# A change to a kernel

A Trainium2 kernel in raw Bass. Each change is traced through the code before it is run; then its result is given, and at the end why.

## The inputs

From the reference program:

~~~python
D_MODEL = 2048
BATCH = 1
SEQ = 256
DEPTH = 2
N_A_LAYERS = DEPTH // 2
N_B_LAYERS = DEPTH - N_A_LAYERS
SSM_WIDTH = D_MODEL // 2
SSM_GROUP = 16
SSM_GROUPS = SSM_WIDTH // SSM_GROUP
SSM_STATE = 64
DT_MIN = 0.001
DT_MAX = 0.1
N_HEADS = 16
HEAD_DIM = 128
N_KV_HEADS = 4
HEADS_PER_KV = N_HEADS // N_KV_HEADS
ATTN_WIDTH = N_HEADS * HEAD_DIM
KV_WIDTH = N_KV_HEADS * HEAD_DIM
N_BRANCH = 3
CMP_BLOCK = 32
CMP_STRIDE = 16
SEL_BLOCK = 64
N_SELECT = 16
WINDOW = 512
Q_BLOCK = 64
B_IN_WIDTH = ATTN_WIDTH * (1 + N_BRANCH) + N_BRANCH * N_HEADS
LN_EPS = 1e-5
DEEPNORM_ALPHA = (2 * DEPTH) ** 0.25
DEEPNORM_BETA = (8 * DEPTH) ** -0.25
MASK_VALUE = -1e30
FORCE_SCORE = 1e6
DEPTH_2 = 1
EPS = 1e-6
CHUNK = 64
A_HEADS = 8
A_DK = 128
A_DV = 128
A_WIDTH = A_HEADS * A_DV
B_QK_HEADS = 4
B_V_HEADS = 8
B_DK = 128
B_DV = 128
B_WIDTH = B_V_HEADS * B_DV
CONV = 4
B_CONV_CH = 2 * B_QK_HEADS * B_DK + B_WIDTH
MIX_WIDTH = A_WIDTH + B_WIDTH
P_HEADS = 8
N_KEYS = 128
P_DKEY = 256
def setup_inputs(seed=0):
    out = dict(first_inputs(seed))
    for name, value in second_inputs(seed + 1).items():
        if name != "x":
            out[name + "_2"] = value
    return out
def setup_inputs(seed=0):
    import zlib
    import numpy as np
    out = dict(_drawn_inputs(seed))
    spreads = {}
    factors = {'a_lam_re': 64.0,
     'a_lam_im': 29.016,
     'a_log_dt': 31.488,
     'a_b_re': 34.808,
     'a_b_im': 36.864,
     'a_c_re': 34.184,
     'a_c_im': 34.304,
     'a_b_glu': 61.037,
     'cmp_pos_k': 64.0,
     'cmp_pos_v': 8.0,
     'hgrn_norm_g_2': 57.886,
     'gdn_norm_g_2': 58.392,
     'final_norm_g_2': 24.596,
     'ffn_norm_g_2': 19.873}
    for name, (base, spread) in spreads.items():
        noise = np.random.default_rng([zlib.crc32(name.encode()), seed]).standard_normal(out[name].shape)
        drawn = base * np.exp(spread * noise) if base else spread * noise
        out[name] = jnp.asarray(drawn.astype(out[name].dtype))
    for name, factor in factors.items():
        out[name] = (out[name] * factor).astype(out[name].dtype)
    return out
~~~

## The kernel

This version passes the check below. Parts that the changes do not touch are left out, as marked.

~~~python
import itertools
from contextlib import ExitStack
import numpy as np
import concourse.bass as bass
from concourse import mybir
F32 = mybir.dt.float32
F32R = mybir.dt.float32r
BF16 = mybir.dt.bfloat16
U32 = mybir.dt.uint32
ALU = mybir.AluOpType
ACT = mybir.ActivationFunctionType
AX = mybir.AxisListType
P = 128
T = 256
TT = T // P
# ... lines 16 to 21 left out
BANKS = 3
BANK = 512
# ... lines 24 to 28 left out
NCMP, CSTRIDE, CBLOCK = (T - 32) // 16 + 1, 16, 32
# ... lines 30 to 37 left out
BVH, BQH = 8, 4
# ... lines 39 to 79 left out
    def __call__(self, ins, sem=None):
        sem = self.own if sem is None else sem
# ... lines 82 to 85 left out
class Kernel:
    def __init__(self, nc, ctx, ins, out):
        self.nc, self.ctx, self.ins, self.out, self.part = nc, ctx, ins, out, []
        self.mem = ctx.enter_context(nc.sbuf_tensor("mem", [P, MEM], F32))
        self.rounded = ctx.enter_context(nc.sbuf_tensor("rounded", [P, ROUNDED], F32R))
        self.ps = ctx.enter_context(nc.psum_tensor("ps", [P, 8, BANK], F32))
# ... lines 92 to 95 left out
        self.bank_free = self.sem("bank_free")
# ... lines 97 to 103 left out
    def sem(self, name):
        handle = self.nc.alloc_semaphore(name)
        self.part.append(handle)
        return handle
# ... lines 108 to 131 left out
    def stream(self, sp, upto, ahead=RAW):
        upto = min(PIECES * upto + ahead, PIECES * AT_EXPERTS + RAW)
        while self.issued < upto:
# ... lines 135 to 138 left out
            src = self.ins[name]
# ... lines 140 to 148 left out
            else:
                if i >= RAW:
                    sp.wait_ge(self.low_done, i - RAW + 1)
                sp.dma_start(self.raw(i % RAW), src[i + shift]).then_inc(self.landed[i % RAW], 16)
# ... lines 153 to 174 left out
        for n, (i, half, kk) in enumerate(KINDS[part % 2]):
# ... lines 176 to 187 left out
    def piece(self, pe, c, act, kind):
        t, part = divmod(c, PIECES)
        if part == 0:
            pe.wait_ge(self.bank_free, t + 1)
        pe.wait_ge(self.low_done, c + 1)
        self.piece_products(c, part, t % BANKS, act, kind).then_inc(self.multiplied, 1)
    def multiply(self, pe, first, n, act, kind, ready=None):
        def body(t, j, g):
            bank = (first + j) % BANKS
            pe.wait_ge(self.bank_free, g * BANKS + (first + j + 1))
# ... lines 198 to 204 left out
    def split_and_drain(self, eng, first, n, split, emit=None):
# ... lines 206 to 208 left out
        def drain(t, j, g):
            if emit:
                eng.wait_ge(self.multiplied, g * PIECES * BANKS + PIECES * (first + j + 1))
                emit((first + j) % BANKS, t).then_inc(self.bank_free, 1)
# ... lines 213 to 219 left out
        for tt in range(TT):
# ... lines 221 to 227 left out
        tt, c = divmod(b, 4)
# ... lines 229 to 231 left out
    def copy_turned(self, act, dst, full, high, tile):
        for b in range(8):
            act.wait_ge(full, b + 1)
            self.nc.scalar.copy(self.turned_bank(dst[0], b), self.bank(b, tile)).then_inc(high, 1)
# ... lines 236 to 240 left out
        for tt in range(TT):
# ... lines 242 to 253 left out
class Residual:
    def __init__(self, k, first, n, act, x, scale, dst, stats, loads):
        self.k, self.first, self.n, self.act, self.x, self.scale, self.dst = k, first, n, act, x, scale, dst
# ... lines 257 to 261 left out
    def drained(self, j):
        return self.first + j + 1 + BANKS
    def fetch(self, sp, upto):
        for i, (to, name, layer) in enumerate(self.loads):
            self.k.stream(sp, self.first + 2 + 2 * i, ahead=0)
            src = self.k.ins[name]
            sp.dma_start(to, src if layer is None else src[layer]).then_inc(self.rows_in, 16)
# ... lines 269 to 281 left out
    def high(self, act):
        k, n = self.k, self.n
        a = k.stepper(act, k.astep)
        def squares(j):
            act.wait_ge(k.bank_free, self.drained(j))
# ... lines 287 to 300 left out
    def low(self, dve):
# ... lines 302 to 305 left out
        for j in range(n + 1):
# ... lines 307 to 309 left out
            if j:
                t = self.first + j - 1
                dve.wait_ge(k.multiplied, PIECES * (t + 1))
                k.nc.vector.scalar_tensor_tensor(
                    out=rows(self.dst, j - 1), in0=rows(self.x, j - 1), scalar=self.scale,
                    in1=k.ps[:, t % BANKS, :].rearrange("p (a n) -> p a n", a=TT), op0=ALU.mult,
                    op1=ALU.add).then_inc(k.bank_free, 1)
                if self.scale != 1.0:
                    dve.wait_ge(k.bank_free, self.drained(j - 1))
# ... lines 319 to 324 left out
STEP = 4
# ... lines 326 to 331 left out
def s5_mixer(k):
    nc, ps, ins = k.nc, k.ps, k.ins
# ... lines 334 to 357 left out
    rows, dst = k.at(8192, 4096), k.at(12288, 4096)
# ... lines 359 to 362 left out
    half = lambda a, h: a[:, 1024 * h:1024 * h + 1024]
    x_in = [k.sem(f"x_landed_{n}") for n in range(PIECES)]
    x_high, x_low = k.sem("x_high"), k.sem("x_low")
    loaded, consts, bc_in, skip_in = (k.sem(n) for n in "s5_params consts_landed s5_matrices s5_channels".split())
# ... lines 367 to 374 left out
    powers, turned, b_copied, c_powers = (k.sem(n) for n in "b_powers b_turned b_copied c_powers".split())
# ... lines 376 to 382 left out
    S_BANK, Y_BANK = (4, 0), (4, 6)
# ... lines 384 to 387 left out
    with nc.Block() as block:
# ... lines 389 to 401 left out
        def _(act):
# ... lines 403 to 422 left out
            def make_dense(out, src, sem):
# ... lines 424 to 451 left out
            for t in range(N_A_IN):
# ... lines 453 to 458 left out
                dst, src = uz[:, t * BANK:(t + 1) * BANK], ps[:, t % BANKS, :]
                if t < N_A_IN // 2:
                    dst = dst.rearrange("p (b l n) -> p b l n", b=2, l=STEP)
                    src = src.rearrange("p (b n l) -> p b l n", b=2, l=STEP)
                nc.scalar.copy(dst, src).then_inc(k.bank_free, 1)
# ... lines 464 to 472 left out
            nc.scalar.copy(mz[:, :, 0:1], zero.unsqueeze(1).to_broadcast([P, 32, 1])).then_inc(decay_wide, 1)
# ... lines 474 to 479 left out
            for h in range(2):
                for s in range(4):
                    rows = slice(32 * s, 32 * s + 32)
                    dst = mats[h].rearrange("p (n c) -> p n c", c=P)[rows, :, 32 * s:32 * s + 32]
                    src = ps[rows, 2 + h, :].rearrange("p (n c) -> p n c", c=32)
                    nc.scalar.copy(dst, src).then_inc(m_copied, 1)
# ... lines 486 to 496 left out
            for h in range(2):
                act.wait_ge(y_sum, 2 * h + 2)
                for n in range(2):
                    j = 4 * h + 2 * n
                    dst = gel[:, j * T:(j + 2) * T].rearrange("p (b n l) -> p b l n", b=2, l=STEP)
                    src = ps[:, Y_BANK[h] + n, :].rearrange("p (b l n) -> p b l n", b=2, l=STEP)
                    nc.scalar.activation(dst, src, ACT.Gelu_apprx_tanh).then_inc(gelu_done, 1)
# ... lines 504 to 507 left out
            for n in range(N_GLU):
# ... lines 509 to 511 left out
                for sub in range(4):
# ... lines 513 to 516 left out
                    last.then_inc(k.bank_free if sub == 3 else sig_done, 1)
# ... lines 518 to 523 left out
        def _(pe):
            def turn(l):
                src = (bb, b2)[min(l, 1)]
# ... lines 527 to 584 left out
            def gated_pieces(first, n, parts, low, glu):
                for t in range(first, first + n):
                    pe.wait_ge(k.bank_free, t + 1)
# ... lines 588 to 612 left out
            pe.wait_ge(k.bank_free, AT_A_IN + 6 + BANKS)
            kernels()
            pe.wait_ge(k.bank_free, AT_A_IN + N_A_IN + BANKS)
# ... lines 616 to 630 left out
        def _(dve):
# ... lines 632 to 635 left out
            tt, ts_, stt = nc.vector.tensor_tensor, nc.vector.tensor_scalar, nc.vector.scalar_tensor_tensor
# ... lines 637 to 797 left out
            for h in range(2):
                dve.wait_ge(sig_done, 3 * h + 3)
                dve.wait_ge(k.bank_free, AT_GLU + h + 1 + BANKS)
# ... lines 801 to 805 left out
            for n in range(N_A_OUT):
# ... lines 807 to 810 left out
                for tt_ in range(TT):
# ... lines 812 to 816 left out
                    else:
                        last.then_inc(k.bank_free, 1)
                dve.wait_ge(k.bank_free, t + 1 + BANKS)
# ... lines 820 to 826 left out
ATT_SRC, GATE_LOW, ATT_OUT, OUTS = ATT + 1024, ATT + 4992, ATT + 3776, 7
# ... lines 828 to 836 left out
    for tt in range(TT):
# ... lines 838 to 843 left out
def attention(k):
    nc, ps = k.nc, k.ps
# ... lines 846 to 856 left out
    src = [k.at(ATT_SRC + CBLOCK * n_cmp * i, CBLOCK * n_cmp) for i in range(2)]
# ... lines 858 to 868 left out
    w_in, w_high, w_low, g_sum, g_done = (k.sem("gate_" + n) for n in "weights w_high w_low sum done".split())
    k_in, v_in, small_in, src_ready, hid_sum, hid_out, out_sum, c_out = (k.sem("cmp_" + n) for n in (
        "k_weights v_weights small_weights raised hidden_sum hidden_gelu sum copied").split())
    (masks, c_scores, c_raised, c_exp, c_norm, s_ready, m_ready, e_ready, turned, c_turned, pt_ready, ct_ready, o_ready,
     o_read, z_ready, y_ready, full, split) = (k.sem("att_" + n) for n in (
# ... lines 874 to 876 left out
    var, root, normed, h_full, h_high, h_low = (k.sem("ln1_" + n) for n in "var root rows turned high low".split())
    def drained(s):
        return AT_KV + s + 1 + BANKS
# ... lines 880 to 882 left out
        tt, h = STEPS[i]
# ... lines 884 to 894 left out
    with nc.Block() as block:
# ... lines 896 to 905 left out
        def _(pe):
            at = [0]
            def upto(p):
                for n in range(at[0], min(p, n_pieces)):
                    if n < PIECES:
                        pe.wait_ge(h_low, TT * (n + 1))
                    k.piece(pe, first + n, hT, kind(n))
                at[0] = max(at[0], p)
# ... lines 914 to 984 left out
            for j in range(HEADS // 2):
                upto(AT_CSCORES + PIECES * j)
                pe.wait_ge(c_out, 2)
                pe.wait_ge(k.bank_free, drained(N_KV + j))
# ... lines 989 to 1025 left out
        def _(act):
            a = k.stepper(act, k.astep)
            at = [0]
            def drain(s):
# ... lines 1030 to 1035 left out
                nc.scalar.copy(k.at(to, BANK), ps[:, (AT_KV + s) % BANKS, :]).then_inc(k.bank_free, 1)
            def upto(p):
                for n in range(at[0], min(p + HIGH_AHEAD, n_pieces)):
                    k.high(act, first + n)
                    if n >= PIECES + HIGH_AHEAD and (n - HIGH_AHEAD) % PIECES == 0:
                        drain((n - HIGH_AHEAD) // PIECES - 1)
                at[0] = max(at[0], min(p + HIGH_AHEAD, n_pieces))
# ... lines 1043 to 1070 left out
            def silu(m, b0, b1):
                act.wait_ge(k.bank_free, drained(N_KV + 8 + 3 * m + b1 - 1))
# ... lines 1073 to 1080 left out
            for p in range(1, AT_STEP[0]):
                upto(p)
                if p in AT_W1:
                    i, c = w1_parts[AT_W1.index(p)]
# ... lines 1085 to 1099 left out
            for p in range(AT_STEP[0], n_pieces + 1):
# ... lines 1101 to 1106 left out
                if p - 2 in AT_STEP:
                    exps(AT_STEP.index(p - 2))
                if p - 4 in AT_STEP:
                    copy(AT_STEP.index(p - 4))
                if p - 8 in AT_STEP:
                    scale(AT_STEP.index(p - 8))
                if p in AT_Z:
                    silu(AT_Z.index(p), 0, 3)
# ... lines 1115 to 1117 left out
            def y_high(j):
                act.wait_ge(full, j + 1)
                act.wait_ge(k.multiplied, first + n_pieces - 3 + j // 2)
                nc.scalar.copy(mh[:, j * BANK:(j + 1) * BANK], ps[:, Y_BANKS[j], :]).then_inc(split, 1)
# ... lines 1122 to 1130 left out
        def _(dve):
# ... lines 1132 to 1134 left out
            def upto(p):
                for n in range(at[0], min(p + LOW_AHEAD, n_pieces)):
                    k.low(dve, first + n)
                at[0] = max(at[0], min(p + LOW_AHEAD, n_pieces))
            def raise_source(i):
                dve.wait_ge(small_in, 64)
                dve.wait_ge(k.bank_free, drained(2 * i + 1))
                tiles = kv[:, 2 * i * BANK:(2 * i + 2) * BANK].rearrange("p (h t) -> p h t", t=T)
                places = src[i].rearrange("p (l h b) -> p l h b", l=CBLOCK, h=KVH)
                for h in range(KVH):
                    for half in range(2):
                        ls = slice(16 * half, 16 * half + 16)
                        blocks = tiles[:, h, 16 * half:16 * half + CSTRIDE * NCMP].rearrange("p (b l) -> p l b", l=CSTRIDE)
                        ins = tt_(places[:, ls, h, :], blocks,
                                  pos[i][:, ls].unsqueeze(2).to_broadcast([P, CSTRIDE, NCMP]), ALU.add)
                ins.then_inc(src_ready, 1)
            def raise_scores(tt):
# ... lines 1152 to 1154 left out
                v(tt_(c3, ps[:, 6 + tt, 0:240].rearrange("p (h n) -> p h n", n=NCMP),
                      cadd[:, tt * 16:tt * 16 + 15].unsqueeze(1).to_broadcast([P, HEADS, NCMP]), ALU.add))
                v(nc.vector.tensor_reduce(mx, c3, AX.X, ALU.max))
                v(tt_(c3, c3, mx.unsqueeze(2).to_broadcast([P, HEADS, NCMP]), ALU.subtract), c_raised)
            def normalise(tt):
# ... lines 1160 to 1162 left out
                v(tt_(c3, c3, cmul[:, tt * 16:tt * 16 + 15].unsqueeze(1).to_broadcast([P, HEADS, NCMP]), ALU.mult))
# ... lines 1164 to 1231 left out
            for p in range(AT_STEP[0] + 2, n_pieces):
                upto(p)
                if p - 2 in AT_STEP:
                    maxes(AT_STEP.index(p - 2))
                if p == AT_STEP[0] + 3:
                    normalise(1)
                if p - 5 in AT_STEP:
                    copy(AT_STEP.index(p - 5))
                if p in AT_GATED:
                    i = AT_GATED.index(p)
# ... lines 1242 to 1246 left out
            def y_low(j):
                dve.wait_ge(split, j + 1)
# ... lines 1249 to 1260 left out
    s5_mixer(k)
    attention(k)
BDK = 128
MIX_LOW, H3 = 32768, 34816
FFN_G, FFN_ST, FIN_SQ = 4096, 6144, 6656
# ... lines 1266 to 1272 stand in the diff
XN_LOW = 36896
KA, EN, ZB, ZA, HB, KTOK, HG_ST, HG_ATT, RESET, QA = (14336, 16384, 18432, 20480, 22528, 24576, 26624, 28672, 30720, 32768)
TRIU, TRIU_S, TRIL, TRIL_S, LEVELS = 0, P, 2 * P, 3 * P, 4 * P
# ... lines 1276 to 1282 stand in the diff
AT_MIX = PIECES * N_IN2 - 2
def second_mixers(k):
    nc, ps = k.nc, k.ps
    xT = k.split_x(XN_LOW)
    pre, h2, xn = k.at(18432, 4096), k.at(H2, 4096), k.at(8192, 4096)
    moments = k.at(LN2_ST + 96, 32)
    row_sums, msq, rms_roots, rms_rs = (moments[:, 16 + 2 * i:18 + 2 * i] for i in range(4))
    ln_var, ln_root, h2_ready, rows_summed, msq_ready, rms_root, normed_x, x_full, x_high, x_low = (k.sem("ln2_" + n) for n in (
        "var root rows sums means rms_root rms_rows turned high low").split())
    first, n_pieces = PIECES * AT_IN2, PIECES * N_IN2
    w, ba, parts = k.at(W_BETA, KC * 16), k.at(BA, 32), k.split_small(BETA_LOW, KC * 16)
    src, qkv, tok, cw = k.at(PRB, 4096), k.at(QKV, 4096), k.at(TOK, 4096), k.at(GDN_SMALL, 64)
    qkt, xt, nm, am = k.at(QKT, 2048), k.at(QKT, 2048), k.at(NM, 2048), k.at(AM, 2048)
    cm, um, tm, qm = k.at(CM, 2048), k.at(UM, 2048), k.at(TM, 2048), [k.at(QM, 1024), k.at(SQ, 1024)]
    sm = k.at(GDN_SMALL + 64, 512)
    rows = sm[:, 0:16]
    small = {name: sm[:, 16 + 16 * i:32 + 16 * i] for i, name in enumerate(
        "beta x relu low ex g gc ekd egc bg ss rs root na".split())}
    masks = k.at(MASKS, 11 * P)
    levels = masks[:, LEVELS:]
    kd, vn, state, r, oq = qm[0], qm[1], k.at(CM, 1024), k.at(CM + 1024, 1024), k.at(NM, 1024)
# ... lines 1304 to 1307 left out
    half = lambda a, f: a[:, f * 1024:(f + 1) * 1024]
# ... lines 1309 to 1312 left out
    spread = lambda name, tt: small[name][:, tt * 8:tt * 8 + 8].unsqueeze(2).to_broadcast([P, BVH, P])
# ... lines 1314 to 1323 left out
    mixT = mh, ml = k.split_x(MIX_LOW)
    w_in, w_high, w_low, b_sum, ba_ready, conv_in, masks_in, row_in, lb_in, gains_in = (k.sem("mx_" + n) for n in (
        "beta_weights beta_w_high beta_w_low beta_sum beta_copied conv_weights masks rows lower_bounds gains").split())
    conv, conv_pool, silu, turned, copied = (k.sem("cv_" + n) for n in
                                             "convolved convolved_on_pool silu turned copied".split())
    (beta_done, soft_in, soft_exp, soft_add, soft_ln, a_exp, ss_in, ss_root, normed, qk_turned, qk_copied, gc_in, gc_sum,
# ... lines 1330 to 1337 stand in the diff
    (lb_exp, sig, f_ready, logged, centred, exps, scaled, kturned, kt_ready, att_ready, att_masked, ds_ready,
     ho_ready, hs_ready, fac_in, ho_copied) = (k.sem("hg_" + n) for n in (
         "lb_ready sigmoids f_ready log_f centred exps scaled turned k_tokens att_ready att_masked ds_ready "
         "out_ready state_ready fac_in out_copied").split())
    squared, mean, root, gated, full, split = (k.sem("gn_" + n) for n in
                                               "squares means roots gated mix_turned mix_high".split())
    def drained(s):
        return AT_IN2 + s + 1 + BANKS
# ... lines 1346 to 1351 left out
    with nc.Block() as block:
        @block.sync
        def _(sp):
            sp.dma_start(w, k.ins["w_beta"]).then_inc(w_in, 16)
            sp.dma_start(cw, k.ins["conv_w"]).then_inc(conv_in, 16)
# ... lines 1357 to 1365 left out
        def _(pe):
            at = [0]
            def upto(p):
                for n in range(at[0], p):
                    if n < PIECES:
                        pe.wait_ge(x_low, TT * (n + 1))
                    k.piece(pe, first + n, xT, kind(n))
                at[0] = max(at[0], p)
            def turn(n):
                b, tt = divmod(n, 2)
                bank = 4 + n if n < 4 else 3
                pe.wait_ge(silu, 4 * b + 4)
                if n < 4:
# ... lines 1379 to 1389 stand in the diff
                                          stop=True)
                return mm
            block_of = lambda b, n: ps[:, b + n // 4, (n % 4) * P:(n % 4) * P + P]
            head = lambda a, h: a[:, h * P:(h + 1) * P]
            k.turn_rows(pe, xn, normed_x, x_full, AT_IN2)
            upto(AT_BETA)
# ... lines 1396 to 1407 left out
            for n in range(4):
                upto(AT_TURN[n])
# ... lines 1410 to 1412 left out
            pe.wait_ge(copied, 4)
            for n in range(4):
                for j in range(2):
                    for tt in range(TT):
                        c = 2 * n + j
                        mm = nc.tensor.transpose(ps[:, 4 + n, j * T + tt * P:j * T + tt * P + P],
                                                 tok[:, tt * D + c * P:tt * D + c * P + P], k.ident)
                mm.then_inc(qk_turned, 1)
            upto(AT_KK)
# ... lines 1422 to 1439 stand in the diff
            upto(AT_TURN[5])
            turn(5)
            for lv in range(1, NL):
                for f in range(2):
                    p = AT_LEVELS + 4 * (lv - 1) + 2 * f
                    upto(p)
                    pe.wait_ge(u_done, 2 * lv + f)
                    pe.wait_ge(c_ready, 2 * lv + f + 1)
# ... lines 1448 to 1450 left out
                    mm.then_inc(q_sum, 1)
                    if lv > 1:
                        for n in range(8):
                            to = f * 1024 + n * P
                            mm = nc.tensor.transpose(block_of(6, n), um[:, to:to + P], k.ident)
                        mm.then_inc(u_turned, 1)
                    upto(p + 1)
                    pe.wait_ge(q_copied, 2 * (lv - 1) + f + 1)
                    pe.wait_ge(t_done, 2 * (lv - 1) + f + 1)
                    for n in range(8):
# ... lines 1461 to 1466 stand in the diff
            pe.wait_ge(u_done, 2 * NL)
            pe.wait_ge(v_scaled, TT)
            eight(4, lambda h: head(um, h), lambda h: head(v_of(0), h)).then_inc(vn_sum, 1)
            upto(AT_STATE)
            pe.wait_ge(vn_ready, 1)
            pe.wait_ge(kd_ready, 1)
            eight(6, lambda h: head(kd, h), lambda h: head(vn, h)).then_inc(s_sum, 1)
            eight(4, lambda h: head(am, h), lambda h: head(vn, h)).then_inc(o_sum, 1)
# ... lines 1475 to 1477 left out
            k1 = lambda h: qkt[:, (BQH + h // 2) * T + P:(BQH + h // 2) * T + 2 * P]
            q1 = lambda h: qkt[:, (h // 2) * T + P:(h // 2) * T + 2 * P]
# ... lines 1480 to 1487 left out
            eight(4, lambda h: head(am, 8 + h), lambda h: head(vn, h)).then_inc(o_sum, 1)
# ... lines 1489 to 1507 left out
            pe.wait_ge(k.bank_free, drained(19))
# ... lines 1509 to 1560 left out
        def _(act):
            a = k.stepper(act, k.astep)
            at = [0]
            def drain(s):
# ... lines 1565 to 1569 left out
                else:
                    dst = z[1 if s < 24 else 0].rearrange("p (t n) -> p t n", t=TT)
                    ins = nc.scalar.activation(dst[:, :, 256 * (s % 4):256 * (s % 4) + 256],
                                               bank.rearrange("p (t n) -> p t n", t=TT), ACT.Silu)
                ins.then_inc(k.bank_free, 1)
            def upto(p):
                for n in range(at[0], min(p + HIGH_AHEAD, n_pieces)):
                    k.high(act, first + n)
                    if n >= PIECES + HIGH_AHEAD and (n - HIGH_AHEAD) % PIECES == 0:
                        drain((n - HIGH_AHEAD) // PIECES - 1)
                at[0] = max(at[0], min(p + HIGH_AHEAD, n_pieces))
            def convolved(s):
                for j in (2 * s, 2 * s + 1):
                    if j % 4 == 3:
                        act.wait_ge(conv_pool, j // 4 + 1)
                    else:
                        act.wait_ge(conv, j - j // 4 + 1)
                    nc.scalar.activation(qkv[:, j * T:(j + 1) * T], qkv[:, j * T:(j + 1) * T], ACT.Silu).then_inc(silu, 1)
            def turn_out(n):
                b, tt = divmod(n, 2)
                act.wait_ge(turned, n + 1)
                nc.scalar.copy(tok[:, tt * D + b * BANK:tt * D + (b + 1) * BANK],
                               ps[:, 4 + n if n < 4 else 3, :]).then_inc(copied, 1)
# ... lines 1593 to 1618 left out
            convolved(0)
            upto(12)
            act.wait_ge(d_ready, 1)
            a(nc.scalar.activation(nm, nm, ACT.Exp, scale=-1.0), d_exp)
            upto(13)
            a(nc.scalar.activation(am, am, ACT.Exp), d_exp)
# ... lines 1625 to 1627 left out
            convolved(1)
            upto(AT_TURN[1])
# ... lines 1630 to 1633 left out
            convolved(2)
            upto(21)
            convolved(3)
            upto(AT_TURN[3])
# ... lines 1638 to 1642 left out
            convolved(4)
            upto(AT_QK)
            for n in range(4):
                act.wait_ge(qk_turned, n + 1)
                nc.scalar.copy(qkt[:, n * BANK:(n + 1) * BANK], ps[:, 4 + n, :]).then_inc(qk_copied, 1)
            upto(29)
            convolved(5)
            upto(AT_TURN[4])
            turn_out(4)
            upto(AT_TURN[5])
            turn_out(5)
            for lv in range(1, NL):
                for f in range(2):
                    i = 2 * (lv - 1) + f
# ... lines 1657 to 1665 stand in the diff
            upto(AT_VALUES)
            act.wait_ge(vn_sum, 1)
            nc.scalar.copy(vn, wide(4)).then_inc(vn_ready, 1)
            upto(AT_STATE)
            act.wait_ge(s_sum, 1)
            nc.scalar.copy(state, wide(6)).then_inc(s_ready, 1)
# ... lines 1672 to 1677 left out
            act.wait_ge(k.bank_free, drained(11))
# ... lines 1679 to 1721 left out
            def mix_high(i):
# ... lines 1723 to 1725 left out
                nc.scalar.copy(mh[:, b * BANK:(b + 1) * BANK], ps[:, MIX_BANKS[i], :]).then_inc(split, 1)
# ... lines 1727 to 1734 left out
        def _(pool):
# ... lines 1736 to 1740 left out
            for j in range(3, 16, 4):
                pool.wait_ge(k.bank_free, drained(j // 2))
                x, y = src[:, j * T:(j + 1) * T], qkv[:, j * T:(j + 1) * T]
                wj = [cw[:, 4 * j + n:4 * j + n + 1] for n in range(4)]
                g(tt_(y, x, wj[3].to_broadcast([P, T]), ALU.mult))
                for n in range(3):
                    s = 3 - n
                    g(tt_(part[:, s:], x[:, 0:T - s], wj[n].to_broadcast([P, T - s]), ALU.mult))
                    g(tt_(y[:, s:], y[:, s:], part[:, s:], ALU.add), conv_pool if n == 2 else None)
        @block.vector
        def _(dve):
            v = k.stepper(dve, k.vstep)
            tt_, ts_, stt = nc.vector.tensor_tensor, nc.vector.tensor_scalar, nc.vector.scalar_tensor_tensor
            at = [0]
            def upto(p):
                for n in range(at[0], min(p + LOW_AHEAD, n_pieces)):
                    k.low(dve, first + n)
                at[0] = max(at[0], min(p + LOW_AHEAD, n_pieces))
            def convolve(j):
                upto(2 * j + 6 - j % 2)
                if j % 4 == 3:
                    return
                dve.wait_ge(k.bank_free, drained(j // 2))
                x, y = src[:, j * T:(j + 1) * T], qkv[:, j * T:(j + 1) * T]
                wj = [cw[:, 4 * j + n:4 * j + n + 1] for n in range(4)]
                v(ts_(y, x, wj[3], None, ALU.mult))
                for n in range(3):
# ... lines 1768 to 1773 stand in the diff
            k.norm_moments(v, k.at(LN2_ST, 96), 48, moments, ln_var)
            g, b, g_x = k.at(LN2_G, 2048), k.at(LN2_B, 2048), k.at(RMS_G, 2048)
            def mean_square(tt):
                dve.wait_ge(rows_summed, tt + 1)
                v(ts_(msq[:, tt:tt + 1], row_sums[:, tt:tt + 1], 1.0 / D, EPS, ALU.mult, ALU.add), msq_ready)
# ... lines 1779 to 1804 left out
            dt = rows[:, 8:16].unsqueeze(1).to_broadcast([P, TT, 8])
# ... lines 1806 to 1808 left out
            v(ts_(small["relu"], small["x"], 0.0, None, ALU.max))
            v(ts_(small["low"], small["x"], -1.0, None, ALU.mult))
# ... lines 1811 to 1813 left out
            v(ts_(small["ex"], small["ex"], 1.0, None, ALU.add), soft_add)
            dve.wait_ge(a_exp, 1)
            v(ts_(small["na"][:, 0:8], small["na"][:, 0:8], -1.0, None, ALU.mult))
# ... lines 1817 to 1820 left out
            v(ts_(oml, lb, -1.0, 1.0, ALU.mult, ALU.add))
# ... lines 1822 to 1824 left out
            v(tt_(th(small["g"]), th(small["relu"]), small["na"][:, 0:8].unsqueeze(1).to_broadcast([P, TT, 8]), ALU.mult),
              gc_in)
            v(nc.vector.tensor_copy(m3(xt), small["g"].unsqueeze(2).to_broadcast([P, 16, P])), gb_ready)
            dve.wait_ge(conv_in, 16)
            convolve(0)
            convolve(1)
# ... lines 1831 to 1835 left out
            v(tt_(m3(nm), m3(ps[:, 4:8, :].rearrange("p b n -> p (b n)")),
                  small["gc"].unsqueeze(2).to_broadcast([P, 16, P]), ALU.subtract), gr_read)
            v(nc.vector.tensor_copy(small["ekd"].unsqueeze(2), m3(nm)[:, :, P - 1:P]))
            v(ts_(am, nm, 0.0, None, ALU.min))
            upto(AT_GR + 1)
            v(ts_(nm, nm, 0.0, None, ALU.max), d_ready)
            convolve(2)
            convolve(3)
            upto(14)
            mk = lambda o: masks[:, o:o + P].unsqueeze(1).to_broadcast([P, 16, P])
            dve.wait_ge(masks_in, 32)
            dve.wait_ge(d_exp, 1)
            v(tt_(m3(nm), m3(nm), mk(TRIL_S), ALU.mult))
            convolve(4)
            convolve(5)
# ... lines 1851 to 1854 left out
            v(tt_(m3(nm), m3(nm), small["beta"].unsqueeze(2).to_broadcast([P, 16, P]), ALU.mult))
            convolve(6)
            upto(18)
            dve.wait_ge(d_exp, 2)
            v(tt_(m3(am), m3(am), mk(TRIU), ALU.mult))
            convolve(7)
            upto(22)
            dve.wait_ge(copied, 4)
            x4 = xt.rearrange("p (t c d) -> p t c d", t=TT, d=P)
            v(tt_(x4, qk4, qk4, ALU.mult))
# ... lines 1865 to 1871 stand in the diff
            v(ts_(q_rs, q_rs, float(BDK) ** -0.5, None, ALU.mult))
# ... lines 1873 to 1888 stand in the diff
            for f in range(2):
                level_mask(0, f)
# ... lines 1891 to 1913 stand in the diff
                    upto(AT_LEVELS + 2 * i)
                    if lv > 1:
                        dve.wait_ge(u_turned, i - 1)
                        v(nc.vector.tensor_copy(half(tm, f), wide(6)), t_done)
                    dve.wait_ge(du_sum, i + 1)
                    v(tt_(half(um, f), half(um, f), wide(4), ALU.subtract), u_done)
# ... lines 1920 to 1925 stand in the diff
                        v(tt_(tok4[:, tt, 8:16, :], tok4[:, tt, 8:16, :],
                              small["beta"][:, tt * 8:tt * 8 + 8].unsqueeze(2).to_broadcast([P, 8, P]), ALU.mult),
                          v_scaled)
                    if i == 10:
                        kt = tok[:, 512:1024].rearrange("p (h d) -> p h d", h=BQH).unsqueeze(2).to_broadcast(
                            [P, BQH, 2, P])
                        ek = small["ekd"][:, 0:8].rearrange("p (h r) -> p h r", r=2).unsqueeze(3).to_broadcast(
                            [P, BQH, 2, P])
                        v(tt_(kd.rearrange("p (h r d) -> p h r d", h=BQH, r=2), kt, ek, ALU.mult), kd_ready)
# ... lines 1935 to 1948 left out
            for f in range(2):
                upto(AT_OUT1 + 4 + f)
                dve.wait_ge(sig, 2 * f + 2)
                for h in range(4 * f, 4 * f + 4):
                    bh = hb[:, h * T:(h + 1) * T]
                    v(ts_(bh, bh, oml[:, h:h + 1], lb[:, h:h + 1], ALU.mult, ALU.add), f_ready if h % 4 == 3 else None)
# ... lines 1955 to 1958 left out
            for f in range(2):
# ... lines 1960 to 1963 left out
                v(tt_(fh.unsqueeze(2), last, mid, ALU.subtract))
# ... lines 1965 to 1967 left out
            for f in range(2):
                upto(AT_OUT1 + 13 + 2 * f)
                dve.wait_ge(k.bank_free, drained(15))
                dve.wait_ge(exps, 2 * f + 2)
                v(tt_(half(qa, f), half(qa, f), half(aq, f), ALU.mult), scaled)
                for h in range(4 * f, 4 * f + 4):
                    kh = ka[:, h * T:(h + 1) * T]
                    v(stt(out=kh, in0=kh, scalar=oml[:, h:h + 1], in1=en[:, h * T:(h + 1) * T], op0=ALU.mult,
# ... lines 1976 to 1979 left out
            for tt in range(TT):
                for c in range(NCH):
                    rs = slice(CH * c, CH * c + CH)
                    v(tt_(att[tt][rs].rearrange("p (h s) -> p h s", s=P)[:, :, CH * c:CH * c + CH],
                          ps[rs, 3, tt * 256:tt * 256 + 256].rearrange("p (h c) -> p h c", c=CH),
                          tri[rs].unsqueeze(1).to_broadcast([CH, AH, CH]), ALU.mult),
                      att_masked if c == NCH - 1 else None)
            def means(i):
                v(ts_(nst[:, 32 + 16 * i:48 + 16 * i], nst[:, 16 * i:16 * i + 16], 1.0 / P, EPS, ALU.mult, ALU.add), mean)
            def one_over(i):
                v(nc.vector.reciprocal(nst[:, 96 + 16 * i:112 + 16 * i], nst[:, 64 + 16 * i:80 + 16 * i]))
            def rooted(i, tt):
                own = m3(mix[:, tt * D + i * 1024:tt * D + i * 1024 + 1024])
                o = 96 + 16 * i + 8 * tt
                v(tt_(own, own, nst[:, o:o + 8].unsqueeze(2).to_broadcast([P, 8, P]), ALU.mult))
                v(tt_(own, own, gains[:, i * P:(i + 1) * P].unsqueeze(1).to_broadcast([P, 8, P]), ALU.mult))
# ... lines 1996 to 2024 left out
            dve.wait_ge(k.bank_free, drained(23))
# ... lines 2026 to 2035 left out
            def gates_of(n):
                dve.wait_ge(k.bank_free, drained(24 + n))
                for tt in range(TT):
                    gate(0, tt, 256 * n, 256)
            def mix_low(i):
                b = MIX_TURN[i]
                dve.wait_ge(split, i + 1)
# ... lines 2043 to 2069 left out
def sixteen(k, v, values, out, index):
    vector = k.nc.vector
    v(vector.max(out[:, 0:8], values))
    v(vector.max_index(index[:, 0:8], out[:, 0:8], values))
    v(vector.match_replace(values, out[:, 0:8], values, LOWEST))
    v(vector.max(out[:, 8:16], values))
    v(vector.max_index(index[:, 8:16], out[:, 8:16], values))
def peer(k):
    nc, ps = k.nc, k.ps
# ... lines 2079 to 2081 left out
    k.spilled, f_mean, f_root, normed, h_full, h_high, h_low = (k.sem("fn_" + n) for n in (
        "rows_spilled means roots rows turned high low").split())
    final, f_rows = k.at(10240, 4096), k.at(8192, 2048)
    fin_in, fin_squared, fin_mean, fin_root, fin_recip, fin_scaled, out_first, out_second, out_stored = (
        k.sem("fin_" + n) for n in "rows squares means roots reciprocals scaled first second stored".split())
# ... lines 2087 to 2105 left out
    keys_in, copied, sums, raised, e_done, chosen, turned, e_out = (k.sem("pq_" + n) for n in (
        "keys copied sums raised exps chosen turned turned_out").split())
    dist = [k.at(GDIST + P * b, P) for b in range(2)]
    rows_ready, last_row, cols_ready, product, placed, merged = (k.sem("gm_" + n) for n in (
        "rows_ready last_row_ready cols_ready product placed merged").split())
    stored, gelu_done, gated, g_high, g_low, y_full, y_free, reloaded = (k.sem("ex_" + n) for n in (
        "stored gelu_done gated g_high g_low y_full y_free rows_reloaded").split())
# ... lines 2113 to 2116 left out
    PER = 2 * PIECES * BODY
# ... lines 2118 to 2146 left out
    with nc.Block() as block:
        @block.sync
        def _(sp):
            def load(c, tile, part, m=0, looped=False):
                sp.wait_ge(k.low_done, m * PER + (c - RAW + 1))
                at_ = PIECES * tile + part
                src = (k.ins["experts"][bass.ds(m * PER + at_, 1)].rearrange("a p n -> (a p) n") if looped
                       else k.ins["experts"][at_])
                sp.dma_start(k.raw(c % RAW), src).then_inc(k.landed[c % RAW], 16)
# ... lines 2156 to 2177 left out
        def _(pe):
            def scores(h):
                pe.wait_ge(k.bank_free, AT_WQ + h + 1 + BANKS)
                if h >= 5:
                    pe.wait_ge(copied, h - 4)
# ... lines 2183 to 2218 left out
            def turn(i):
                pe.wait_ge(chosen, i + 1)
                if i == 0:
                    pe.wait_ge(copied, PH)
# ... lines 2223 to 2298 left out
        def _(act):
# ... lines 2300 to 2304 left out
            def copy(h):
                act.wait_ge(sums, h + 1)
                nc.scalar.copy(sc.rearrange("p (t n) -> p t n", t=TT)[:, :, h * 256:(h + 1) * 256],
                               ps[:, 3 + h % 5, :].rearrange("p (t n) -> p t n", t=TT)).then_inc(copied, 1)
# ... lines 2309 to 2361 left out
            for h in range(PH):
# ... lines 2363 to 2368 left out
                nc.scalar.copy(qry[:, h * BANK:(h + 1) * BANK], ps[:, (AT_WQ + h) % BANKS, :]).then_inc(k.bank_free, 1)
# ... lines 2370 to 2411 left out
        def _(dve):
            v = k.stepper(dve, k.vstep)
            tt_, ts_ = nc.vector.tensor_tensor, nc.vector.tensor_scalar
# ... lines 2415 to 2421 left out
            def best_keys(h):
                dve.wait_ge(copied, h + 1)
# ... lines 2424 to 2440 left out
            for h in range(PH):
                for n in range(PIECES):
                    if h or n >= RAW:
                        k.low(dve, PIECES * (AT_WQ + h) + n)
                    if h >= 3:
                        if n == 0:
                            dve.wait_ge(copied, h - 2)
                        best_row(h - 3, n)
            low(2)
            dve.wait_ge(copied, PH - 2)
# ... lines 2451 to 2582 left out
            ts_(final[:, 0:3 * BANK], final[:, 0:3 * BANK], fin[:, 14:15], None, ALU.mult).then_inc(out_first, 1)
# ... lines 2584 to 2662 left out
def build(nc, shapes):
    ins = {name: nc.dram_tensor(name, shape, F32, kind="ExternalInput").ap() for name, shape in shapes.items()}
# ... lines 2665 to 2675 left out
~~~

## The check

Each version is built for the chip and then run in the instruction-level simulator with its race detector on. The run must end, and the outputs must be finite and agree with the reference within bounds. A version can fail by a data race, a semaphore race, a deadlock, NaN or inf, wrong values, a read of memory that it has not written, or a refusal by the build. The simulator fills memory that was never written with NaN and refuses most reads of bytes that still belong to an earlier tile.

## Change 1, to the kernel above

~~~diff
--- before.py
+++ after.py
@@ -1266,7 +1266,7 @@
 H2, MIX = 0, 4096
 AF, AQ, AI = 8192, 10240, 12288
 PRB, QKV, TOK = 14336, 18432, 22528
-CM, UM, TM, QM = 14336, 16384, 18432, 20480
+CM, UM, TM, QM = 14336, 6144, 18432, 20480
 NM, AM, QKT = 26624, 28672, 30720
 MASKS, GDN_SMALL, BA, W_BETA, BETA_LOW = 32768, 34176, 34752, 34784, 35040
 HG_LG, HG_TRI, GAINS, NORM_ST, HG_FAC, SQ = 35168, 35232, 35264, 35520, 35680, 35744
@@ -1276,7 +1276,8 @@
 NL = 7
 HG_CH = T // CH
 AT_BETA, AT_GC, AT_GR, AT_QK, AT_KK, AT_FIRST, AT_LEVELS = 3, 9, 11, 28, 30, 32, 36
-AT_TURN = (15, 15, 23, 23, 31, 33, 43, 45)
+AT_TURN = (17, 17, 23, 23, 31, 33, 47, 49)
+AT_QKEYS = (41, 43)
 AT_VALUES = AT_LEVELS + 4 * (NL - 1)
 AT_STATE, AT_READ, AT_VALUES1, AT_OUT1 = AT_VALUES + 1, AT_VALUES + 3, AT_VALUES + 5, AT_VALUES + 6
 AT_ATT, AT_KTURN, AT_CHUNKS, CHUNK_GAP = AT_OUT1 + 17, AT_OUT1 + 18, AT_OUT1 + 21, 2
@@ -1330,8 +1331,8 @@
      gc_copied, gb_ready, gr_sum, gr_read, d_ready, d_exp, e_ready, v_scaled) = (k.sem("gg_" + n) for n in (
          "beta low exp one_plus log a_exp squares roots normed qk_turned qk_copied g_ready gc_sum gc_copied g_spread "
          "gc_rows rows_read diffs exps small_exp values_scaled").split())
-    (kk_sum, n_ready, c_ready, q_sum, q_copied, du_sum, t_done, u_done, first_turned, u_turned) = (k.sem("gs_" + n) for n in (
-        "kk_sum n_ready c_ready q_sum q_copied du_sum t_done u_done c0_turned u_turned").split())
+    (kk_sum, n_ready, c_ready, q_sum, q_copied, du_sum, t_done, u_done, first_turned, u_turned, qk_sum, qk_read) = (k.sem("gs_" + n) for n in (
+        "kk_sum n_ready c_ready q_sum q_copied du_sum t_done u_done c0_turned u_turned qk_sum qk_read").split())
     (vn_sum, vn_ready, kd_ready, o_sum, s_sum, s_ready, ks_sum, r_ready, qs_sum, qs_read, o0_out, o1_out) = (
         k.sem("go_" + n) for n in (
             "values_sum values kd_ready out_sum state_sum state ks_sum r_ready qs_sum qs_read out0_copied out1").split())
@@ -1379,11 +1380,22 @@
                     pe.wait_ge(gr_read, 1)
                 else:
                     pe.wait_ge(copied, n)
+                if n == 6:
+                    pe.wait_ge(qk_read, TT)
                 for j in range(4):
                     c = 4 * b + j
                     mm = nc.tensor.transpose(ps[:, bank, j * P:(j + 1) * P], qkv[:, c * T + tt * P:c * T + tt * P + P],
                                              k.ident)
                 mm.then_inc(turned, 1)
+            def query_keys(tt):
+                pe.wait_ge(copied, 6)
+                if tt:
+                    pe.wait_ge(qk_read, tt)
+                for h in range(BQH):
+                    q_at, k_at = h * T + tt * P, (BQH + h) * T + tt * P
+                    mm = nc.tensor.matmul(ps[:, 3, h * P:(h + 1) * P], qkt[:, k_at:k_at + P], qkt[:, q_at:q_at + P],
+                                          start=True, stop=True)
+                mm.then_inc(qk_sum, 1)
             def eight(b, lhs, rhs):
                 for h in range(BVH):
                     mm = nc.tensor.matmul(ps[:, b + h // 4, (h % 4) * P:(h % 4) * P + P], lhs(h), rhs(h), start=True,
@@ -1422,18 +1434,16 @@
             pe.wait_ge(qk_copied, 4)
             for tt in range(TT):
                 for h in range(BQH):
-                    q_at, k_at = h * T + tt * P, (BQH + h) * T + tt * P
+                    k_at = (BQH + h) * T + tt * P
                     mm = nc.tensor.matmul(ps[:, 4 + tt, h * P:(h + 1) * P], qkt[:, k_at:k_at + P], qkt[:, k_at:k_at + P],
                                           start=True, stop=True)
-                    mm = nc.tensor.matmul(ps[:, 6 + tt, h * P:(h + 1) * P], qkt[:, k_at:k_at + P],
-                                          qkt[:, q_at:q_at + P], start=True, stop=True)
                 mm.then_inc(kk_sum, 1)
             upto(AT_TURN[4])
             turn(4)
             for f in range(2):
                 upto(AT_FIRST + f)
                 pe.wait_ge(c_ready, f + 1)
-                pe.wait_ge(n_ready, 4)
+                pe.wait_ge(n_ready, 2)
                 for n in range(8):
                     mm = nc.tensor.transpose(block_of(4 + 2 * f, n), cm[:, f * 1024 + n * P:f * 1024 + n * P + P], k.ident)
                 mm.then_inc(first_turned, 1)
@@ -1461,6 +1471,8 @@
                         to = f * 1024 + n * P
                         mm = nc.tensor.matmul(block_of(4, n), tm[:, to:to + P], head(qm[f], n), start=True, stop=True)
                     mm.then_inc(du_sum, 1)
+                    if p + 1 in AT_QKEYS:
+                        query_keys(AT_QKEYS.index(p + 1))
                     if p + 1 in AT_TURN[6:]:
                         turn(6 + AT_TURN[6:].index(p + 1))
             upto(AT_VALUES)
@@ -1657,9 +1669,9 @@
                     upto(AT_LEVELS + 2 * i)
                     act.wait_ge(q_sum, i + 1)
                     nc.scalar.copy(qm[f], wide(4)).then_inc(q_copied, 1)
-                    if i in (0, 2):
+                    if i in (2, 4):
                         upto(AT_LEVELS + 2 * i + 1)
-                        convolved(6 + i // 2)
+                        convolved(5 + i // 2)
                     if AT_LEVELS + 2 * i + 1 in AT_TURN[6:]:
                         upto(AT_LEVELS + 2 * i + 1)
                         turn_out(6 + AT_TURN[6:].index(AT_LEVELS + 2 * i + 1))
@@ -1768,6 +1780,10 @@
                     s = 3 - n
                     v(stt(out=y[:, s:], in0=x[:, 0:T - s], scalar=wj[n], in1=y[:, s:], op0=ALU.mult, op1=ALU.add),
                       conv if n == 2 else None)
+            def by_product(dst, f, b):
+                two = half(dst, f).rearrange("p (h r s) -> p h r s", h=BQH, r=2)
+                return tt_(two, ps[:, b, :].rearrange("p (h s) -> p h s", h=BQH).unsqueeze(2).to_broadcast(
+                    [P, BQH, 2, P]), two, ALU.mult)
             def level_mask(lv, f):
                 mask = levels[:, lv * P:(lv + 1) * P].unsqueeze(1).to_broadcast([P, 8, P])
                 v(tt_(m3(half(cm, f)), m3(half(nm, f)), mask, ALU.mult), c_ready)
@@ -1865,7 +1881,9 @@
             upto(23)
             v(nc.vector.tensor_reduce(th(small["ss"]), x4, AX.X, ALU.add))
             v(ts_(small["ss"], small["ss"], EPS, None, ALU.add), ss_in)
+            upto(24)
             convolve(8)
+            upto(25)
             dve.wait_ge(ss_root, 1)
             v(nc.vector.reciprocal(small["rs"], small["root"]))
             q_rs = th(small["rs"])[:, :, 0:4]
@@ -1873,16 +1891,13 @@
             for tt in range(TT):
                 v(tt_(qk4[:, tt], qk4[:, tt], small["rs"][:, tt * 8:tt * 8 + 8].unsqueeze(2).to_broadcast([P, 8, P]),
                       ALU.mult), normed)
-                upto(25 + tt)
+                upto(26)
             for j in (9, 10, 11):
                 convolve(j)
             upto(28)
             for f in range(2):
                 dve.wait_ge(kk_sum, f + 1)
-                for b, dst in ((4 + f, nm), (6 + f, am)):
-                    two = half(dst, f).rearrange("p (h r s) -> p h r s", h=BQH, r=2)
-                    v(tt_(two, ps[:, b, :].rearrange("p (h s) -> p h s", h=BQH).unsqueeze(2).to_broadcast(
-                        [P, BQH, 2, P]), two, ALU.mult), n_ready)
+                v(by_product(nm, f, 4 + f), n_ready)
             upto(29)
             eye = k.ident.unsqueeze(1).to_broadcast([P, 8, P])
             dve.wait_ge(conv_pool, 2)
@@ -1891,23 +1906,12 @@
                 upto(30 + f)
             for f in range(2):
                 v(tt_(m3(half(tm, f)), eye, m3(half(cm, f)), ALU.subtract), t_done)
-                convolve(12 + f)
+                upto(32 + f)
             for f in range(2):
                 dve.wait_ge(first_turned, f + 1)
-                dve.wait_ge(conv_pool, 3 + f)
-                if f == 1:
-                    j = 14
-                    dve.wait_ge(k.bank_free, drained(7))
-                    x, y = src[:, j * T:(j + 1) * T], qkv[:, j * T:(j + 1) * T]
-                    wj = [cw[:, 4 * j + n:4 * j + n + 1] for n in range(4)]
-                    v(ts_(y, x, wj[3], None, ALU.mult))
-                    for n in range(3):
-                        s = 3 - n
-                        v(stt(out=y[:, s:], in0=x[:, 0:T - s], scalar=wj[n], in1=y[:, s:], op0=ALU.mult, op1=ALU.add),
-                          conv if n == 2 else None)
                 v(tt_(m3(half(um, f)), eye, m3(wide(4 + 2 * f)), ALU.subtract), u_done)
                 level_mask(1, f)
-                upto(32 + f)
+                upto(34 + f)
             for lv in range(1, NL):
                 for f in range(2):
                     i = 2 * (lv - 1) + f
@@ -1920,6 +1924,11 @@
                     if lv < NL - 1:
                         upto(AT_LEVELS + 2 * i + 1)
                         level_mask(lv + 1, f)
+                    if i < 3:
+                        convolve(12 + i)
+                    if i in (3, 4):
+                        dve.wait_ge(qk_sum, i - 2)
+                        v(by_product(am, i - 3, 3), qk_read)
                     if i in (7, 9):
                         tt = (i - 7) // 2
                         dve.wait_ge(copied, 8)
~~~

### Trace

1. The diff, in order.
   - `UM` moves from 16384 to 6144, 2048 columns.
   - `AT_TURN` entries 0 and 1 go 15 to 17, entries 6 and 7 go 43/45 to 47/49. `AT_QKEYS = (41, 43)` is new.
   - Semaphores `qk_sum` and `qk_read` are added.
   - PE: `turn(6)` waits `qk_read`; `query_keys` writes bank 3; the kk loop loses its key-query products into banks 6/7; the `n_ready` wait drops 4 to 2; `query_keys` is called in the level loop.
   - ACT: `convolved(6)` and `convolved(7)` move from i=0,2 to i=2,4.
   - DVE: helper `by_product`; `upto` targets shift; `am` products move to i=3,4; channels 12, 13, 14 are convolved at i=0,1,2; the waits `conv_pool, 3 + f` go.

2. Does the new UM hit live data? It covers 6144..8191. `h2` is 0..4095, `AF` starts at 8192, and `mix` is 4096..8191, so UM is the tt=1 half of `mix`. The tt=0 output lands in 4096..6143, clear of UM. The tt=1 recurrent output belongs at 7168..8191, after the second values product, the last shown use of `um`. The writes that raise `o0_out` and `o1_out` are in left-out lines, but the mix layout `tt * D + i * 1024` separates the first one. Early users, such as the LN2 gains, have unseen addresses and are consumed before x is turned. No conflict is shown.

3. Why the move matters: `src` channel j sits at 14336+256j, so channels 12..15 are 17408..18431, inside the old UM. They are now read while `um` is live, and with UM at 6144 nothing overwrites them. CM (14336..16383) covers channels 0..7 only, and its mask is written after `conv_pool` 2. On the output side, `qkv` channels 12..15 are 21504..22527; TM is 18432..20479 and `qm[0]` is 20480..21503. Disjoint. `qm[0]` overlays channels 8..11, whose last reader `turn(5)` precedes the first `q_sum` on PE; the Trainium skill states that matmuls complete in program order.

4. Do the removed waits on `conv_pool` 3 and 4 protect anything else? The pool reads `src` channels 11 and 15 and writes `qkv` 11 and 15. None lies under the new `um`. Channel 11 is read by ACT only after `conv_pool` 3, channel 15 after `conv_pool` 4, and PE's turns wait `silu` 12 and 16. The pool's scratch `part` is defined in left-out lines. If it lay in SQ, `qm[1]` at i=1 would lose its order; the printed `small` names use columns 16..239 of the 512-wide `sm`, leaving room for a 256-column scratch. No fault can be rested on this; it stays a residual risk.

5. Banks in the kk phase. PE now writes only banks 4 and 5 after `qk_copied` 4. DVE reads 4+f once each, giving `n_ready` = 2, and PE waits 2 before the transposes into 4..7. Banks 6/7 were last read by the ACT copies counted in `qk_copied` 4. Closed with exact counts.

6. Bank 3. p + 1 = 37 + 2i, so 41 is i=2, 43 is i=3, 47 is i=5, 49 is i=6.
   - `turn(5)`, then `turn_out(5)` brings `copied` to 6.
   - i=2: `query_keys(0)` waits `copied` 6, writes bank 3, `qk_sum`=1.
   - DVE i=3 waits `qk_sum` 1, multiplies half 0 of `am`, `qk_read`=1.
   - PE i=3: `query_keys(1)` waits `qk_read` 1, `qk_sum`=2.
   - DVE i=4 waits 2, multiplies half 1, `qk_read`=2.
   - PE i=5: `turn(6)` waits `copied` 6 and `qk_read` 2.
   - ACT i=5 copies, `copied`=7; i=6 `turn(7)` waits 7; ACT makes it 8.
   Each reader is waited for before the next writer, even between DVE and ACT. Banks 0..2 alone serve the stream.

7. Can PE i=3 and DVE i=3 wait on each other? PE increments `du_sum` to 4 before `query_keys(1)`. DVE i=3 needs `du_sum` 4, then `upto(43)`, then `qk_sum` 1 from i=2. PE has issued pieces 0..42. The bodies of `high` and `low` are left out, so their slot waits are unseen; the lead constants let DVE ask for the buffers of pieces PE has already issued. ACT reaches `upto(42)` and, after the copy for `q_sum` 4, starts `upto(44)`. Its drain at n-HIGH_AHEAD=40 asks only for tile 9; the one at 44 comes past this point. No cycle appears. `turn(6)` at i=5 likewise needs DVE i=4, which needs `du_sum` 5 and `qk_sum` 2, both earlier on PE.

8. The convolution counts. `conv` is incremented by channels other than 3 mod 4: channel 12 is the 10th, 13 the 11th, 14 the 12th. ACT i=2 asks for 12-3+1=10 and 11, supplied by DVE i=0 and i=1. ACT copies `qm` before that wait, so PE can produce `du_sum` 1 and 2. ACT i=4 asks for 12, supplied at DVE i=2, and `conv_pool` 4. `silu` reaches 16 there, before `turn(6)` at i=5. DVE i=7 waits `copied` 8, supplied at ACT i=6. `convolve` carries its own `bank_free` wait, replacing the removed inline block.

9. Early shifts. PE and ACT both use 17 through `AT_TURN`. ACT's `upto(17)` drains tile 3 after 16 multiplied pieces, and PE has issued 17. DVE keeps `upto(14)` through `upto(18)` there, and `turn(0)` needs `silu` 4 from channels 0..3 and `gr_read` 1. `upto(24)`, `upto(25)`, `upto(26)` end at the same 26 as before the wait chain to channel 9. `upto(32 + f)` and `upto(34 + f)` finish before PE's first level needs `u_done` 2 at piece 36; `turn(5)` needs `c_ready` 2, given after `upto(30)`. The order holds.

10. Values: does anything read `am` before its product? The listed readers, `head(am, h)` and `head(am, 8 + h)`, follow `kd_ready`, incremented at DVE i=10 through stepper `v`, after i=3 and i=4. `qkt` is still read later as `k1` and `q1`, its tt=1 columns, and no printed line writes it between the `qk_copied` copies and i=3. The operands are `qkt[k_at]` as lhsT and `qkt[q_at]` as rhs, the same as before; bank 3 with four 128-column heads is 512 fp32, one bank. The `start=True` matmuls are single products, and the clearing of written bits across the bank, stated by the Trainium skill, harms no accumulation. DVE takes one PSUM input, which is legal.

11. Weighing: no certain fault is found. The riskiest new access is `query_keys(1)` overwriting bank 3, closed by `pe.wait_ge(qk_read, tt)`. What remains is the unseen place of `part`, unseen users of 6144..8191, and the slot waits in `high` and `low`. The forecast is a pass.

Verdict before the run: it passes the check (chance of passing: 79 in 100).

### Result

The version passed the check. It also gave the right result on a Trainium2 chip.

## Why change 1 passed

A near version failed with a data race:

~~~text
RaceCondition: Single-core race (core 0)
WRITE(mem) without proper synchronization with prior op READ(mem) which is Pool instruction #32, but this WRITE is only synchronized with Pool instructions through #31.
Prior Instruction I-17496 :  PL TensorTensor wait:S[bank_free]>=77 out=[dt.float32@mem_set+29072:[[45776, 128], [1, 256]]] in=[dt.float32@mem_set+24976:[[45776, 128], [1, 256]], dt.float32@mem_set+41039:[[45776, 128], [0, 256]]] op=AluOpType.mult  update:S[pool_step]++1
[cut]
~~~

From that version to this one:

~~~diff
--- before.py
+++ after.py
@@ -1267,5 +1267,5 @@
 AF, AQ, AI = 8192, 10240, 12288
 PRB, QKV, TOK = 14336, 18432, 22528
-CM, UM, TM, QM = 14336, 16384, 18432, 20480
+CM, UM, TM, QM = 14336, 6144, 18432, 20480
 NM, AM, QKT = 26624, 28672, 30720
 MASKS, GDN_SMALL, BA, W_BETA, BETA_LOW = 32768, 34176, 34752, 34784, 35040
~~~

The riskiest spot is the reading of `src` channels 12 to 15, columns 17408 to 18431. Change 1 moves `convolve(12 + i)` into the levels and drops `dve.wait_ge(conv_pool, 3 + f)`, so `um` is written while those columns still wait for readers. `CM, UM, TM, QM = 14336, 6144, 18432, 20480` keeps it right: `um` becomes 6144 to 8191, off `src`.

The near version had `UM` at 16384, so its second half was 17408 to 18431. In the message, out minus in is 4096, which is `QKV` minus `PRB`. Taking 6800 as the base of `mem`, the Pool read is at 18176, channel 15, and the scalar is column 63 of `cw`, which is `wj[3]` of that channel. The two versions differ only in the columns of `um`, so the unnamed write is a write to `um` in its second half, and by order it fits the DVE's first write of `half(um, 1)`. Its wait on `first_turned` reaches back through `turn(4)` and `silu` 12 to `conv_pool` 3, so through channel 11 only. That fits "only synchronized with Pool instructions through #31". The removed `conv_pool` 4 wait had covered channel 15.

The deciding rule, from the code and the message: another engine's write over a Pool input needs a wait that covers that Pool read, or its own columns.

The trace in hindsight. The forecast was right. Step 3 decided it, placing channels 12 to 15 inside the old `UM` and outside the new one; step 4 listed the removed `conv_pool` waits. One false step on the order, 9: "`upto(32 + f)` and `upto(34 + f)` finish before PE's first level needs `u_done` 2". In the code `upto(35)` stands after the increment that makes `u_done` 2, so that wait does not cover it. Step 2 also errs in calling the second values product "the last shown use of `um`": the last use printed is the first one, `eight(4, lambda h: head(um, h), lambda h: head(v_of(0), h))`, and the second lies in left-out lines. The counts in steps 5 to 8 recompute correctly. Step 2 on the output columns, step 4 on `part`, and step 7 on the slot waits and on PIECES rested on left-out lines. The clean run settles for the checker the users of 6144 to 8191, the place of `part` and the absence of a deadlock; the chip gave the right result.

To carry over. When a change delays reads of a buffer and drops the waits before a write to an overlapping one, compute both column ranges and check that the write's buffer has moved clear of every late reader, on Pool as well as on the writing engine.
